# A change to a kernel

A Trainium2 kernel in raw Bass. Each change is traced through the code before it is run; then its result is given, and at the end why.

## The inputs

From the reference program:

~~~python
D_MODEL = 1024
BATCH = 1
SEQ = 512
DEPTH = 1
MIX_WIDTH = D_MODEL
N_BRANCH = 3
CONV_A_K = 3
CONF_K = 31
CHUNK = 128
SGU_HEADS = 8
SGU_HEAD_DIM = MIX_WIDTH // SGU_HEADS
D_FF = 4 * D_MODEL
EPS = 1e-6
IN_COLS = 3 * MIX_WIDTH + 2 * MIX_WIDTH + 2 * MIX_WIDTH + N_BRANCH * D_MODEL
SPLITS = tuple(int(s) for s in np.cumsum([MIX_WIDTH] * 7 + [D_MODEL] * 2))
kernel_name = "hybrid_conv_sgu_gated_block"
_drawn_inputs = setup_inputs
def setup_inputs(seed: int = 0) -> dict:
    key = jax.random.key(seed)
    ks = jax.random.split(key, 24)
    n = jax.random.normal
    f32 = jnp.float32
    def gain(k, shape):
        return 1.0 + 0.05 * n(k, shape, f32)
    return {
        "x": n(ks[0], (BATCH, SEQ, D_MODEL), f32),
        "norm_mix_pre": gain(ks[1], (DEPTH, D_MODEL)),
        "norm_mix_post": gain(ks[2], (DEPTH, D_MODEL)),
        "norm_ffn_pre": gain(ks[3], (DEPTH, D_MODEL)),
        "norm_ffn_post": gain(ks[4], (DEPTH, D_MODEL)),
        "w_in": n(ks[5], (DEPTH, D_MODEL, IN_COLS), f32) * D_MODEL ** -0.5,
        "conv_a_w": n(ks[6], (DEPTH, CONV_A_K, MIX_WIDTH), f32) * CONV_A_K ** -0.5,
        "conf_dw_w": n(ks[7], (DEPTH, CONF_K, MIX_WIDTH), f32) * CONF_K ** -0.5,
        "conf_dw_b": 0.02 * n(ks[8], (DEPTH, MIX_WIDTH), f32),
        "conf_ln_g": gain(ks[9], (DEPTH, MIX_WIDTH)),
        "conf_ln_b": 0.02 * n(ks[10], (DEPTH, MIX_WIDTH), f32),
        "sgu_ln_g": gain(ks[11], (DEPTH, MIX_WIDTH)),
        "sgu_ln_b": 0.02 * n(ks[12], (DEPTH, MIX_WIDTH), f32),
        "sgu_ws": n(ks[13], (DEPTH, SGU_HEADS, CHUNK, CHUNK), f32) * CHUNK ** -0.5,
        "sgu_b": 1.0 + 0.1 * n(ks[14], (DEPTH, SGU_HEADS, CHUNK), f32),
        "w_branch": n(ks[15], (DEPTH, N_BRANCH, MIX_WIDTH, D_MODEL), f32) * MIX_WIDTH ** -0.5,
        "w_out": n(ks[16], (DEPTH, D_MODEL, D_MODEL), f32) * D_MODEL ** -0.5,
        "w_ff1": n(ks[17], (DEPTH, D_MODEL, D_FF), f32) * D_MODEL ** -0.5,
        "w_ff2": n(ks[18], (DEPTH, D_FF, D_MODEL), f32) * D_FF ** -0.5,
    }
def setup_inputs(seed=0):
    import zlib
    import numpy as np
    out = dict(_drawn_inputs(seed))
    spreads = {}
    factors = {'conf_dw_b': 4.471,
     'conf_ln_g': 2.931,
     'conf_ln_b': 8.0,
     'sgu_ln_g': 4.687,
     'sgu_ln_b': 8.0}
    for name, (base, spread) in spreads.items():
        noise = np.random.default_rng([zlib.crc32(name.encode()), seed]).standard_normal(out[name].shape)
        drawn = base * np.exp(spread * noise) if base else spread * noise
        out[name] = __import__('jax').numpy.asarray(drawn.astype(out[name].dtype))
    for name, factor in factors.items():
        out[name] = (out[name] * factor).astype(out[name].dtype)
    return out
~~~

## The kernel

This version passes the check below. Parts that the changes do not touch are left out, as marked.

~~~python
from contextlib import ExitStack
import concourse.bass as bass
from concourse import mybir
F32 = mybir.dt.float32
F32R = mybir.dt.float32r
ALU = mybir.AluOpType
ACT = mybir.ActivationFunctionType
P = 128
D = 1024
SEQ = 512
KT = D // P
CH = SEQ // P
# ... lines 13 to 16 left out
QUARTERS = 4
# ... lines 18 to 21 left out
RAW = 2
# ... lines 23 to 39 left out
U_OUT = U_GATE + 3 * 2 * KT
U_FF = U_OUT + KT
HALF_T = SEQ // 2
UP, DOWN = 0, 1
ORDER = ((1, 2, 5, 3, 6, 7, 4), (5, 1, 2, 3, 6, 7, 4))
PER_BLOCK = 2 * len(ORDER[UP])
PER_QUARTER = 2 * PER_BLOCK
UNITS = U_FF + QUARTERS * PER_QUARTER
BLOCK_UNITS = KT
SET_OF = {1: "11", 2: "12", 4: "22", 5: "22-21", 3: "21+12-11-22", 6: "21-22-11", 7: "11-21"}
# ... lines 50 to 93 stand in the diff
    return 6 if product == 2 else up_bank(q, product)
ON_TOP_OF = {6: 1, 7: 6, 4: 7, 3: 5}
ADDS = {1: (1, 0, 1), 2: (1, 0, 1), 5: (0, 1, -1), 3: (1, 1, -1), 6: (1, 1, -1), 7: (0, 1, -1), 4: (0, 0, 1)}
FIRST_SUMS = tuple((0, product) for product in (5, 1, 3, 4))
def is_read(q, product):
    return product != 2 or q == QUARTERS - 1
def sums_after(q, product, t):
    earlier = sum(2 * is_read(p, n) for p in range(q) for n in ORDER[DOWN])
    for n in ORDER[DOWN]:
# ... lines 103 to 112 left out
N_OWN, N_NEXT = sum(TAPS_OWN), sum(TAPS_NEXT)
# ... lines 114 to 118 left out
class Count:
    def __init__(self, first, i=None, per=0):
        self.first, self.i, self.per = first, i, per
    def plus(self, n):
        return Count(self.first + n, self.i, self.per)
    def times(self, n, more=0):
        here = n * self.first + more
        return here if self.i is None else self.i * (n * self.per) + here
    @property
    def ring(self):
        return self.first % RING
    @property
    def raw(self):
        return self.first % RAW
    def loads(self):
        here = 16 * (self.first // RAW + 1)
# ... lines 135 to 140 stand in the diff
            place[name] = -(-nc.sbuf_base // 32) * 32
            return ctx.enter_context(nc.sbuf_tensor(name, shape, dt))
        def over(name, shape, first, skip=0, dt=F32):
            return nc.alloc_sbuf_tensor_at(name, shape, dt, offset=place[first] + 4 * skip)
        def sem(name):
            return ctx.enter_context(nc.semaphore(name))
        raw = sb("raw", [P, RAW, D])
        w_hi = sb("w_hi", [P, RING, D], F32R)
        w_lo = sb("w_lo", [P, RING, D], F32R)
# ... lines 150 to 155 left out
        wide = sb("wide", [P, CH * D])
# ... lines 157 to 160 left out
        row = [glu_flat[:, n * D:(n + 1) * D] for n in range(3)]
        weighted = glu_flat[:, 3 * D:4 * D]
# ... lines 163 to 191 left out
        ps = ctx.enter_context(nc.psum_tensor("ps", [P, 8, 512], F32))
        raw_v = over("raw_v", [P, 2, D], "v_tile")
        raw_d = over("raw_d", [P, 2, D], "conf", 2 * D)
        slots = [raw[:, 0, :], raw[:, 1, :], raw_v[:, 0, :], raw_v[:, 1, :], weighted, row[2],
                 row[0], row[1], raw_d[:, 0, :], raw_d[:, 1, :]]
        def set_over(name, first, skip=0, many=4):
            return over(name, [P, many, CH, HALF_T], first, skip * D, dt=F32R)
# ... lines 199 to 208 left out
        for name, n in H_SLOT.items():
            hs_hi[name], hs_lo[name] = (h_hi[:, n], h_lo[:, n]) if n < 4 else (h22_hi[:, 0], h22_lo[:, 0])
        def plain(name, first, skip=0):
            return over(name, [P, CH, HALF_T], first, skip * D)
# ... lines 213 to 215 left out
        h_of = {"22": plain("h22", "duo"), "21": plain("h21", "y_a"), "11": plain("h11", "conf", 0),
                "12": plain("h12", "conf", 1)}
        back = over("back", [P, CH, D], "b_hi")
        end = over("end", [P, 4, D], "b_lo")
# ... lines 220 to 227 stand in the diff
        table_ready = sem("table_ready")
        xt_loaded = [sem(f"xt_loaded{n}") for n in range(len(X_LOADS))]
        half_loaded = sem("half_loaded")
        half_hi = sem("half_hi")
# ... lines 232 to 241 left out
        w_lo_ready = sem("w_lo_ready")
# ... lines 243 to 245 left out
        sumsq_ready = sem("sumsq_ready")
# ... lines 247 to 264 left out
        a_step = sem("a_step")
# ... lines 266 to 269 left out
        spatial_done = sem("spatial_done")
        u_ready = sem("u_ready")
        s_step = sem("s_step")
# ... lines 273 to 291 left out
        y_c_lo = sem("y_c_lo")
        block_done = sem("block_done")
        mixed_in = sem("mixed_in")
# ... lines 295 to 298 left out
        mixed_kept = [sem(f"mixed_kept{n}") for n in range(CH)]
# ... lines 300 to 315 left out
        def block_whole(engine, c, half, before, first_unit):
            if c < CH - 1:
                engine.wait_ge(block_done, before + BLOCKS.index((c, half)) + 1)
            else:
                engine.wait_ge(unit_done, first_unit + CH * (half + 1))
        block = ctx.enter_context(nc.Block())
        @block.sync
        def _(sp):
            def load(unit, slot):
                sp.dma_start(raw[:, slot, :], units_d[unit]).then_inc(raw_loaded[slot], 16)
            def x_load(c):
                sp.dma_start(resid[:, c, :], x_d[c * P:(c + 1) * P, :]).then_inc(x_loaded[c], 16)
            def xt_load(n):
                ks = X_LOADS[n]
                sp.dma_start(xt[:, ks[0]:ks[-1] + 1, :], xt_d[ks[0]:ks[-1] + 1].rearrange("k p t -> p k t")
                             ).then_inc(xt_loaded[n], 16)
            sp.dma_start(raw[:, 0, 0:HALF], units_d[0, :, 0:HALF]).then_inc(half_loaded, 16)
            sp.dma_start(raw[:, 0, HALF:], units_d[0, :, HALF:]).then_inc(raw_loaded[0], 16)
# ... lines 334 to 336 left out
            for u in range(RAW, 3 * RAW):
                sp.wait_ge(w_lo_ready, u - RAW + 1)
                load(u, u % RAW)
                if u == RAW:
                    xt_load(4)
                elif u < 2 * RAW + 1:
                    for c in range(CH // 2):
                        x_load(CH // 2 * (u - RAW - 1) + c)
            sp.dma_start(cols[:, :, :], cols_d).then_inc(cols_loaded, 16)
            with sp.Fori(3, U_FF // RAW) as i:
# ... lines 347 to 413 stand in the diff
            sp.dma_start(end_row, rows_d[ROW_FFN_POST:ROW_FFN_POST + 1, :].to_broadcast([P, D])
                         ).then_inc(end_row_loaded, 16)
            sp.dma_start(back[:, :, :], kept_d.rearrange("(c p) n -> p c n", p=P)).then_inc(back_loaded, 16)
            for n, c in enumerate(FINAL):
                for half in range(2):
                    sp.wait_ge(out_ready, 2 * n + half + 1)
                    w = slice(half * HALF, (half + 1) * HALF)
                    sp.dma_start(out_d[c * P:(c + 1) * P, w], by_token[:, c, w]).then_inc(out_stored, 16)
            sp.wait_ge(out_stored, 16 * 2 * CH)
        @block.gpsimd
        def _(pool):
            nc.gpsimd.memset(power[:, :], -0.5).then_inc(consts_ready, 1)
            nc.gpsimd.memset(ident[:, :], 0.0).then_inc(consts_ready, 1)
            nc.gpsimd.memset(mean_of[:, :], 1.0 / D).then_inc(consts_ready, 1)
# ... lines 428 to 433 left out
            def inverse_rms(n, column, second=None):
                nonlocal steps
                pool.wait_ge(sumsq_ready, max(column, second or 0) + 1)
                other = 0.0 if second is None else sumsq[:, second:second + 1]
                nc.gpsimd.tensor_scalar(meansq[:, n:n + 1], sumsq[:, column:column + 1], other, EPS,
                                        ALU.add, ALU.add).then_inc(meansq_step, 1)
# ... lines 440 to 445 left out
            def load_spatial(j, slot):
                pool.dma_start(ws_raw[:, slot, :], ws_d[j]).then_inc(spatial_loaded[slot], 16)
                pool.dma_start(bs_row[:, slot, :],
                               bs_d[j:j + 1, :].to_broadcast([P, P])).then_inc(spatial_loaded[slot], 16)
            def mask_spatial(slot, loads):
                pool.wait_ge(spatial_loaded[slot], loads)
                nc.gpsimd.affine_select(out=ws_raw[:, slot, :], in_=ws_raw[:, slot, :],
# ... lines 453 to 456 left out
            pool.wait_ge(bn_ready, 3 * CH)
            nc.gpsimd.tensor_scalar(v_rstd[:, 0, :], mv[:, :, 1], 1.0, EPS, ALU.mult,
                                    ALU.add).then_inc(v_rstd_ready, 1)
# ... lines 460 to 470 stand in the diff
                    pool.wait_ge(s_step, 3 * KT)
                    nc.gpsimd.tensor_copy(u_act[:, :], conf[:, j, :]).then_inc(chan_sum, 1)
                else:
                    pool.wait_ge(chan_sum, j)
                    nc.gpsimd.tensor_tensor(u_act[:, :], u_act[:, :], conf[:, j, :],
                                            ALU.add).then_inc(chan_sum, 1)
            for j in range(1, KT):
                pool.wait_ge(squared, j + 1)
                if j > 1:
# ... lines 480 to 516 stand in the diff
                nc.gpsimd.tensor_scalar(meansq[:, 3 * CH + n:3 * CH + n + 1],
                                        sumsq[:, 4 * CH + first:4 * CH + first + 1], EPS, 0.0,
                                        ALU.add, ALU.add).then_inc(meansq_step, 1)
        @block.scalar
        def _(act):
            def copy_hi(dst, src, scale=1.0):
                return nc.scalar.activation(dst, src, ACT.Copy, scale=scale)
            def split_hi(u, into=None, free=True):
                act.wait_ge(raw_loaded[u.raw], u.loads())
                if free and u.first >= RING:
                    act.wait_ge(unit_done, u.times(1, 1 - RING))
                copy_hi(w_hi[:, u.ring, :] if into is None else into,
# ... lines 529 to 541 stand in the diff
            def after(u):
                act.wait_ge(unit_done, u.times(1, 1))
            def sum_squares(n, src, dump):
                nc.scalar.activation(dump, src, ACT.Square, scale=1 / ROOT_D,
                                     accum_out=sumsq[:, n:n + 1]).then_inc(sumsq_ready, 1)
# ... lines 547 to 560 left out
            act.wait_ge(raw_loaded[0], 16)
# ... lines 562 to 570 left out
            for n in range(2 * CH):
                u = Count(U_V + n)
                after(u)
                for c in SUMSQ_BEFORE.get(n, ()):
# ... lines 575 to 577 left out
                    if c >= 2:
                        act.wait_ge(sumsq_ready, c - 1)
# ... lines 580 to 585 left out
                xn_hi(NORMED_BEHIND.get(n, ()))
                if n % CH == CH - 1:
                    half = n // CH
                    for c in range(CH):
                        act.wait_ge(rstd_ready, c + 1)
# ... lines 591 to 603 stand in the diff
                act.wait_ge(glu_ready, j.times(1, 1))
                nc.scalar.activation(conf[:, tile, :], glu[:, tile, 0:SEQ], ACT.Identity,
                                     bias=cols[:, tile, COL_CONF_B:COL_CONF_B + 1],
                                     scale=cols[:, tile, COL_CONF:COL_CONF + 1]
                                     ).then_inc(tap0_ready, 1)
                if j.first:
                    act.wait_ge(spatial_done, j.times(1))
                act.wait_ge(v_normed, CH)
                nc.scalar.activation(v_tile[:, :, :], by_token[:, :, bass.ds(j.times(P), P)],
                                     ACT.Copy).then_inc(v_tile_ready, 1)
                after(u.plus(2))
                if j.first:
                    act.wait_ge(prod_ready, j.times(1))
                nc.scalar.activation(h_copy, ps[:, 2, :], ACT.Copy).then_inc(h_copied, 1)
# ... lines 618 to 623 stand in the diff
                nc.scalar.activation(y_a[:, :], prod[:, 0:SEQ], ACT.Copy,
# ... lines 625 to 630 stand in the diff
                if j.first:
                    act.wait_ge(s_step, j.times(3))
                nc.scalar.activation(u_act[:, :], ps[:, 5, :],
                                     ACT.Gelu_apprx_tanh).then_inc(u_ready, 1)
                split_hi(u.plus(5 + RING))
                act.wait_ge(s_step, j.times(3, 3))
                copy_hi(c_hi[:, tile, :], y_s[:, :]).then_inc(y_s_hi, 1)
            for b in range(2):
                mix_tile(Count(U_MIX + PER_TILE * b), Count(b), b)
            with act.Fori(0, KT // 2 - 1) as i:
                for b in range(2):
                    mix_tile(Count(U_MIX + PER_TILE * (2 + b), i, 2 * PER_TILE), Count(2 + b, i, 2), b)
            def gate(u, n, b):
                after(u)
                if n.first >= 2:
# ... lines 646 to 682 left out
            act.wait_ge(y_c_lo, KT)
            act.dma_start(resid[:, :, :], x_d.rearrange("(c p) n -> p c n", p=P)).then_inc(x_again, 16)
            for n, r in enumerate((ROW_MIX_POST, ROW_FFN_PRE)):
                act.dma_start(row[n], rows_d[r:r + 1, :].to_broadcast([P, D])).then_inc(rows_again, 16)
# ... lines 687 to 703 left out
            def x_turned(c):
                for g in range(2):
                    act.wait_ge(turned, 2 * c + g + 1)
                    src = ps[:, 2 * c + g, :].rearrange("p (k t) -> p k t", k=CH)
                    if c < 2:
                        name = ("11", "12")[g]
                        dst = x_of[name][:, :, part(c)]
                        nc.scalar.activation(dst, src, ACT.Copy).then_inc(x_copied, 1)
                        act.wait_ge(x_copied, 2 * c + g + 1)
                        copy_hi(xs_hi[name][:, :, part(c)], dst).then_inc(x_hi_ready, 1)
                    elif g == 0:
                        nc.scalar.activation(x_of["21"][:, :, part(c)], src, ACT.Copy).then_inc(x_copied, 1)
                    else:
                        copy_hi(xs_hi["22"][:, :, part(c)], src).then_inc(x_hi_ready, 1)
                if c >= 2:
                    if c == 2:
                        act.wait_ge(block_done, len(BLOCKS) - 2)
                    if c == 3:
                        act.wait_ge(unit_done, U_FF)
# ... lines 723 to 727 left out
            for c in range(CH):
# ... lines 729 to 738 left out
                act.wait_ge(mixed_in, 4 * c + 3)
# ... lines 740 to 743 left out
            def done(q, f, product, h):
                act.wait_ge(unit_done, ff_unit(q, f, product, h) + 1)
# ... lines 746 to 749 left out
            def keep(q, product, name, h=None):
                bank = up_bank(q, product)
                if h is None:
                    dst, src = h_of[name][:, :, :], ps[:, bank:bank + 2, :]
                    src = src.rearrange("p b (e t) -> p (b e) t", e=2)
                else:
                    dst = h_of[name][:, 2 * h:2 * h + 2, :]
                    src = ps[:, bank + h, :].rearrange("p (e t) -> p e t", e=2)
                nc.scalar.activation(dst, src, ACT.Copy).then_inc(kept, 1)
# ... lines 759 to 765 left out
            for q in range(QUARTERS):
# ... lines 767 to 783 left out
                if q == 0:
                    act.wait_ge(x_lo_ready, 8)
                    act.wait_ge(mixed_in, 4 * CH)
# ... lines 787 to 832 left out
                for product in ORDER[DOWN]:
# ... lines 834 to 843 left out
                    for n, (c, half) in enumerate(SQUARES):
# ... lines 845 to 847 left out
                        if n >= 2:
                            act.wait_ge(sumsq_ready, 4 * CH + n - 1)
                        sum_squares(4 * CH + n, by_token[:, c, half * HALF:(half + 1) * HALF],
                                    ps[:, 4 + n % 2, :])
                        if (c, 1 - half) in SQUARES[:n]:
                            last = 3 * CH + FINAL.index(c)
                            act.wait_ge(sumsq_ready, 4 * CH + n + 1)
# ... lines 855 to 858 left out
        def _(dve):
# ... lines 860 to 864 left out
            def split_lo(u, into=None, hi=None):
                dve.wait_ge(w_hi_ready, u.times(1, 1))
                lo(w_lo[:, u.ring, :] if into is None else into, raw[:, u.raw, :],
                   w_hi[:, u.ring, :] if hi is None else hi).then_inc(w_lo_ready, 1)
            def ff_lo(u, into=None, hi=None):
                dve.wait_ge(w_hi_ready, u + 1)
                lo(w_lo[:, u % RING, :] if into is None else into, slots[ff_slot(u)],
                   w_hi[:, u % RING, :] if hi is None else hi).then_inc(w_lo_ready, 1)
# ... lines 873 to 885 left out
            lo(w_lo[:, 0, HALF:], raw[:, 0, HALF:], w_hi[:, 0, HALF:]).then_inc(w_lo_ready, 1)
# ... lines 887 to 924 left out
            def conf_taps(tile, first, many, before):
                for n in range(many):
# ... lines 927 to 929 left out
                    nc.vector.scalar_tensor_tensor(
                        out=conf[:, tile, :], in0=glu[:, tile, k:k + SEQ],
                        scalar=cols[:, tile, COL_CONF + k:COL_CONF + k + 1], in1=conf[:, tile, :],
                        op0=ALU.mult, op1=ALU.add).then_inc(conf_tap, 1)
            def mix_tile(u, j, b, first):
# ... lines 935 to 972 left out
                for k in range(1, CONV_A):
                    if k > 1:
                        dve.wait_ge(a_step, j.times(3, k - 1))
                    nc.vector.scalar_tensor_tensor(
                        out=y_a[:, :], in0=prod[:, k:k + SEQ],
                        scalar=cols[:, tile, COL_A + k:COL_A + k + 1], in1=y_a[:, :],
                        op0=ALU.mult, op1=ALU.add).then_inc(a_step, 1)
                after(u.plus(4))
                dve.wait_ge(a_step, j.times(3, 2))
                nc.vector.tensor_tensor(y_a[:, :], ps[:, 4, :], y_a[:, :], ALU.mult).then_inc(a_step, 1)
# ... lines 983 to 988 left out
                dve.wait_ge(spatial_done, j.times(1, 1))
                nc.vector.scalar_tensor_tensor(out=bias[:, :], in0=ps[:, 7, 0:P],
                                               scalar=cols[:, tile, COL_SGU_B:COL_SGU_B + 1],
                                               in1=bs_row[:, b, :], op0=ALU.mult,
                                               op1=ALU.add).then_inc(s_step, 1)
                dve.wait_ge(s_step, j.times(3, 1))
                by_chunk = "p (c t) -> p c t"
                nc.vector.scalar_tensor_tensor(out=y_s[:, :].rearrange(by_chunk, c=CH),
# ... lines 997 to 999 left out
                                               op0=ALU.mult, op1=ALU.add).then_inc(s_step, 1)
                dve.wait_ge(u_ready, j.times(1, 1))
                dve.wait_ge(s_step, j.times(3, 2))
                nc.vector.tensor_tensor(y_s[:, :], y_s[:, :], u_act[:, :], ALU.mult).then_inc(s_step, 1)
# ... lines 1004 to 1008 left out
            with dve.Fori(0, KT // 2 - 1) as i:
                for b in range(2):
                    mix_tile(Count(U_MIX + PER_TILE * (2 + b), i, 2 * PER_TILE), Count(2 + b, i, 2), b,
                             first=False)
            last = KT - 1
            conf_taps(last, 1 + N_OWN, N_NEXT, lambda n: KT * N_OWN + last * N_NEXT + n)
            def add_branch(u, n, j, b, first=False):
                after(u.plus(1))
                dve.wait_ge(gate_ready, n.times(1, 1))
                into = merged[:, j.times(1), :] if first else y_a[:, :]
# ... lines 1019 to 1023 left out
                if not first:
                    dve.wait_ge(gated, n.times(1, 1))
                    nc.vector.tensor_tensor(merged[:, j.times(1), :], merged[:, j.times(1), :],
                                            y_a[:, :], ALU.add).then_inc(merged_ready, 1)
# ... lines 1028 to 1041 left out
            for j in range(KT):
# ... lines 1043 to 1050 left out
                if j == 5:
                    dve.wait_ge(stat_done, 2)
                    nc.vector.tensor_scalar(y_s[:, :], ps[:, 5, :], EPS, None, ALU.add).then_inc(var_step, 1)
# ... lines 1054 to 1066 left out
                for t in SILU_TILES.get(j, ()):
                    dve.wait_ge(y_c_hi, t + 1)
                    lo(b_lo[:, t, :], nrm[:, t, :], b_hi[:, t, :], 0.5).then_inc(y_c_lo, 1)
# ... lines 1070 to 1084 left out
            def x_lo(name, done, at=slice(0, HALF_T)):
                dve.wait_ge(x_hi_ready, done)
                lo(xs_lo[name][:, :, at], x_of[name][:, :, at], xs_hi[name][:, :, at]).then_inc(x_lo_ready, 1)
            def x_turned(c):
# ... lines 1089 to 1092 left out
                src = ps[:, 2 * c + 1, :].rearrange("p (k t) -> p k t", k=CH)
                dve.wait_ge(x_copied, c + 3)
                dve.wait_ge(x_hi_ready, 2 * c + 1)
                dve.wait_ge(mixed_kept[0], 16)
                dve.wait_ge(sumsq_ready, CH + 3)
                nc.vector.tensor_tensor(x_of["22-21"][:, :, part(c)], src, x_of["21"][:, :, part(c)],
                                        ALU.subtract).then_inc(x_diff, 1)
                lo(xs_lo["22"][:, :, part(c)], src, xs_hi["22"][:, :, part(c)]).then_inc(x_lo_ready, 1)
# ... lines 1101 to 1103 left out
            for c in range(CH):
                if c == CH - 1:
                    x_turned(c - 1)
                for half in range(2):
                    w = slice(half * HALF, (half + 1) * HALF)
                    dve.wait_ge(sumsq_ready, CH + 3 * c + half + 1)
                    nc.vector.tensor_tensor(by_token[:, c, w], ps[:, 2 * c + half, :], row[0][:, w],
                                            ALU.mult).then_inc(mixed_in, 1)
                dve.wait_ge(rstd_ready, CH + 2 * c + 1)
                dve.wait_ge(mixed_in, 4 * c + 2)
                nc.vector.scalar_tensor_tensor(out=resid[:, c, :], in0=by_token[:, c, :],
                                               scalar=rstd[:, CH + 2 * c:CH + 2 * c + 1],
                                               in1=resid[:, c, :], op0=ALU.mult,
                                               op1=ALU.add).then_inc(mixed_in, 1)
                dve.wait_ge(mixed_in, 4 * c + 3)
                nc.vector.tensor_tensor(by_token[:, c, :], resid[:, c, :], row[1],
                                        ALU.mult).then_inc(mixed_in, 1)
                if 0 < c < CH - 1:
                    x_turned(c - 1)
                if c == CH - 1:
                    ff_lo(U_FF + 2)
                dve.wait_ge(rstd_ready, CH + 2 * c + 2)
                dve.wait_ge(mixed_in, 4 * c + 4)
# ... lines 1127 to 1129 left out
                for n in {CH - 2: (0, 1), CH - 1: (3,)}.get(c, ()):
                    ff_lo(U_FF + n)
            def minus(dst, first, second):
                return nc.vector.scalar_tensor_tensor(out=dst[:, :, :], in0=first[:, :, :], scalar=-1.0,
                                                      in1=second[:, :, :], op0=ALU.mult, op1=ALU.subtract)
            def done(q, f, product, h):
                dve.wait_ge(unit_done, ff_unit(q, f, product, h) + 1)
            def split_behind(q, f, product, h):
# ... lines 1138 to 1148 stand in the diff
                    at, src = h_of[name][:, :, :], ps[:, bank:bank + 2, :].rearrange("p b (e t) -> p (b e) t", e=2)
                else:
                    at = h_of[name][:, 2 * h:2 * h + 2, :]
                    src = ps[:, bank + h, :].rearrange("p (e t) -> p e t", e=2)
                nc.vector.tensor_tensor(at, src, at, ALU.add).then_inc(joined, 1)
            def set_lo(q, name):
                dve.wait_ge(set_hi_ready, len(H_ORDER) * q + H_ORDER.index(name) + 1)
                lo(hs_lo[name], h_of[SOURCE[name]][:, :, :], hs_hi[name]).then_inc(set_lo_ready, 1)
            def difference(q, n, first, second):
                nc.vector.tensor_tensor(h_of[first if n == 1 else second][:, :, :], h_of[first][:, :, :],
                                        h_of[second][:, :, :], ALU.subtract).then_inc(hidden_diff, 1)
            def half_of(n_half):
                return slice(n_half * HALF, (n_half + 1) * HALF)
            def add_product(q, product, t):
                m_half, n_half, sign = ADDS[product]
                if sums_after(q, product, t) > 2:
                    dve.wait_ge(mlp_sum, sums_after(q, product, t) - 2)
                y = by_token[:, 2 * m_half + t, half_of(n_half)]
                src = ps[:, down_bank(q, product) + t, :]
                if (q, product) in FIRST_SUMS:
                    nc.vector.tensor_scalar(y, src, float(sign), None, ALU.mult).then_inc(mlp_sum, 1)
# ... lines 1170 to 1175 left out
            def finish(n, halves=(0, 1)):
# ... lines 1177 to 1182 left out
                for half in halves:
                    nc.vector.scalar_tensor_tensor(out=by_token[:, c, half_of(half)],
# ... lines 1185 to 1187 left out
                                                   op1=ALU.add).then_inc(out_ready, 1)
            for q in range(QUARTERS):
# ... lines 1190 to 1204 left out
                done(q, UP, 2, 1)
                if q == 0:
                    split_behind(q, UP, 2, 1)
                dve.wait_ge(kept, 5 * q + 2)
# ... lines 1209 to 1222 stand in the diff
                    nc.vector.tensor_tensor(x_of["11-21"][:, :, :], x_of["11"][:, :, :], x_of["21"][:, :, :],
                                            ALU.subtract).then_inc(x_diff, 1)
                if q:
                    set_lo(q, "22")
# ... lines 1227 to 1274 left out
                minus(h_of["12"], h_of["11"], h_of["12"]).then_inc(hidden_diff, 1)
                if q == 0:
                    dve.wait_ge(turned, 2 * CH)
                for n, product in enumerate(ORDER[DOWN]):
# ... lines 1279 to 1291 stand in the diff
                    if q == QUARTERS - 1 and product == 7:
                        dve.wait_ge(out_weighted, 4)
                        finish(0)
                    if q == QUARTERS - 1 and product == 4:
# ... lines 1296 to 1300 left out
                    done(q, DOWN, product, 1)
                    if is_read(q, product) and product != 5:
                        add_product(q, product, 1)
                    for h in range(2):
                        if q == QUARTERS - 1 and product == 6:
                            dve.wait_ge(mlp_sum, sums_after(q, product, 1))
                            weigh(2 + h, 1)
                        split_behind(q, DOWN, product, h)
# ... lines 1309 to 1311 left out
                    if q < QUARTERS - 1:
# ... lines 1313 to 1326 left out
        def _(pe):
# ... lines 1328 to 1334 left out
            def ready(u):
                pe.wait_ge(w_lo_ready, u.times(1, 1))
# ... lines 1337 to 1360 left out
            def turn(n, c, banks):
                pe.wait_ge(normed, n + 1)
                for g in range(2):
                    for k in range(4):
                        at = (4 * g + k) * P
# ... lines 1366 to 1425 left out
            with pe.Fori(0, KT // 2) as i:
                for b in range(2):
# ... lines 1428 to 1436 left out
                    mm.then_inc(spatial_done, 1)
# ... lines 1438 to 1457 left out
            channel_unit(first_gate.plus(1), b_hi, b_lo, 1, lambda k: pe.wait_ge(y_c_lo, k + 1))
# ... lines 1459 to 1488 left out
            def down_tile(q, product, t):
                hi, low = hs_hi[SET_OF[product]], hs_lo[SET_OF[product]]
                again = on(product) or (product == 2 and q > 0)
                at = slice(t * P, (t + 1) * P)
# ... lines 1493 to 1517 left out
            for q in range(QUARTERS):
# ... lines 1519 to 1525 left out
                for product in ORDER[DOWN]:
                    for h in range(2):
                        ready(Count(ff_unit(q, DOWN, product, h)))
                    pe.wait_ge(set_lo_ready, len(H_ORDER) * q + H_ORDER.index(SET_OF[product]) + 1)
# ... lines 1530 to 1576 left out
~~~

## The check

Each version is built for the chip and then run in the instruction-level simulator with its race detector on. The run must end, and the outputs must be finite and agree with the reference within bounds. A version can fail by a data race, a semaphore race, a deadlock, NaN or inf, wrong values, a read of memory that it has not written, or a refusal by the build. The simulator fills memory that was never written with NaN and refuses most reads of bytes that still belong to an earlier tile.

## Change 1, to the kernel above

~~~diff
--- before.py
+++ after.py
@@ -50,44 +50,30 @@
 X_DONE = {"11": 4, "12": 4, "22": 7, "22-21": 8, "21+12-11-22": 9, "21-22-11": 10, "11-21": 11}
 H_ORDER = ("22", "22-21", "11", "12", "21+12-11-22", "21-22-11", "11-21")
 H_SLOT = {"22": 4, "22-21": 0, "11-21": 0, "11": 1, "21-22-11": 1, "12": 2, "21+12-11-22": 3}
-LOADED = {1: (0, 0), 2: (1, 0), 3: (1, 1), 5: (0, 0)}
-ADDED = {5: (0, 1), 6: (1, 1), 4: (1, 0), 7: (0, 1)}
+PLAIN = {1: (0, 0), 2: (1, 0), 3: (1, 1)}
+SUMS = (5, 7, 6, 4)
+FIRST_BLOCK = {5: (0, 0), 7: (1, 1), 6: (1, 1), 4: (1, 0)}
+SECOND_BLOCK = {5: (0, 1), 7: (0, 1)}
+SUM_ON_TOP = {6: 5, 4: 6}
+MATRICES = 2 * QUARTERS
 SLOTS = 10
-def slot_of(f, product):
-    return {1: 0, 2: 2, 3: 6, 7: 6}.get(product, 8 if f == DOWN else 4)
+SUM_BYTES = 8192
 def ff_unit(q, f, product, h):
     return U_FF + q * PER_QUARTER + f * PER_BLOCK + 2 * ORDER[f].index(product) + h
 def piece_of(u):
     q, n = divmod(u - U_FF, PER_QUARTER)
     f, n = divmod(n, PER_BLOCK)
     return q, f, ORDER[f][n // 2], n % 2
-def stands_alone(u):
-    return piece_of(u)[:3] == (QUARTERS - 1, DOWN, 7)
-def is_loaded(u):
-    return piece_of(u)[2] in LOADED or stands_alone(u)
-def by_dma(u):
-    return piece_of(u)[2] in (5, 6, 4) or stands_alone(u)
 def ff_slot(u):
-    _, f, product, h = piece_of(u)
-    return (4 if stands_alone(u) else slot_of(f, product)) + h
-def earlier_in_slot(u):
-    return [v for v in range(U_FF, u) if ff_slot(v) == ff_slot(u)]
+    return (u - U_FF) % SLOTS
 def ff_loads(u):
-    many = sum(is_loaded(v) for v in earlier_in_slot(u))
-    return 16 * (U_FF // RAW + 2 * many + 1 if ff_slot(u) < RAW else many + 1)
-def side_loads(q, f):
-    return 16 * (U_FF // RAW + 2 * (2 * q + f) + 2)
-def sums_beside(q, f, h):
-    return 2 * (2 * q + f) + h + 1
-def sums_in_slot(u):
-    return 16 * (sum(by_dma(v) for v in earlier_in_slot(u)) + 1)
-def source(u, added=False):
-    q, f, product, h = piece_of(u)
-    k_half, n_half = (ADDED if added else LOADED)[3 if not added and stands_alone(u) else product]
-    if f == DOWN:
-        k_half = 1 - k_half
-    at = 2 * (2 * k_half + n_half) if f == UP else CH * n_half + 2 * k_half
-    return U_FF + (2 * q + f) * BLOCK_UNITS + at + h
+    many = (u - U_FF) // SLOTS + 1
+    return 16 * (U_FF // RAW + many if ff_slot(u) < RAW else many)
+def block_at(f, block):
+    k_half, n_half = block
+    return 2 * (2 * k_half + n_half) if f == UP else CH * n_half + 2 * (1 - k_half)
+def sum_at(product):
+    return 2 * SUMS.index(product)
 def up_bank(q, product):
     return 4 if product == 2 else 2 * (q % 2) if product in (1, 6, 7, 4) else 2 - 2 * (q % 2)
 def down_bank(q, product):
@@ -135,6 +121,7 @@
         return here if self.i is None else self.i * (16 * self.per // RAW) + here
 def build(nc, x_d, xt_d, gain_d, units_d, cols_d, rows_d, ws_d, bs_d, out_d):
     kept_d = nc.dram_tensor("mixed_kept", (SEQ, D), F32, kind="Internal").ap()
+    sums_d = nc.dram_tensor("weight_sums", (MATRICES * BLOCK_UNITS, P, D), F32, kind="Internal").ap()
     with ExitStack() as ctx:
         place = {}
         def sb(name, shape, dt=F32):
@@ -220,8 +207,10 @@
         end_row = end[:, 0, :]
         last_weighted = {2: end[:, 1, :], 3: end[:, 2, :], 0: end[:, 3, :], 1: over("end_a", [P, D], "a_hi")}
         raw_loaded = [sem(f"raw_loaded{n}") for n in range(SLOTS)]
-        summed = sem("summed")
-        raw_added = [sem(f"raw_added{n}") for n in range(SLOTS)]
+        first_copied = [sem(f"first_copied{f}") for f in range(2)]
+        two_summed = [sem(f"two_summed{f}") for f in range(2)]
+        three_summed = [sem(f"three_summed{f}") for f in range(2)]
+        four_summed = [sem(f"four_summed{f}") for f in range(2)]
         x_loaded = [sem(f"x_loaded{n}") for n in range(CH)]
         x_again = sem("x_again")
         gain_loaded = sem("gain_loaded")
@@ -347,67 +336,45 @@
                 for slot in range(RAW):
                     sp.wait_ge(w_lo_ready, i * RAW + (slot - RAW + 1))
                     load(i * RAW + slot, slot)
-            def ff_load(q, f, product, halves=(0, 1)):
-                for h in halves:
-                    u = ff_unit(q, f, product, h)
-                    slot = ff_slot(u)
-                    if earlier_in_slot(u) and slot < RAW:
-                        sp.wait_ge(summed, sums_beside(q, f, h) - 2)
-                    elif earlier_in_slot(u):
-                        sp.wait_ge(w_lo_ready, earlier_in_slot(u)[-1] + 1)
-                    elif slot < 2:
-                        sp.wait_ge(w_lo_ready, u - RAW + 1)
-                    elif slot < 4:
-                        sp.wait_ge(spatial_done, KT)
-                        sp.wait_ge(a_step, 3 * KT)
-                        sp.wait_ge(s_step, 3 * KT)
-                    elif slot < 6:
-                        sp.wait_ge(y_c_lo, KT)
-                    elif slot < 8:
-                        sp.wait_ge(mixed_in, 4 * CH)
-                    else:
-                        sp.wait_ge(mixed_kept[CH - 2 + h], 16)
-                        sp.wait_ge(sumsq_ready, 4 * CH)
-                    sp.dma_start(slots[slot], units_d[source(u)]).then_inc(raw_loaded[slot], 16)
-            def side_load(q, f):
-                for h in range(2):
-                    sp.wait_ge(w_lo_ready, ff_unit(q, f, 1, h) + 1)
-                    sp.dma_start(slots[h], units_d[source(ff_unit(q, f, 7, h), added=True)]
-                                 ).then_inc(raw_loaded[h], 16)
-            ff_load(0, UP, 1)
-            ff_load(0, UP, 2)
-            ff_load(0, UP, 5)
+            def ff_load(u):
+                q, f, product, h = piece_of(u)
+                slot = ff_slot(u)
+                if u - U_FF >= SLOTS:
+                    sp.wait_ge(w_lo_ready, u - SLOTS + 1)
+                elif slot < 2:
+                    sp.wait_ge(w_lo_ready, u - RAW + 1)
+                elif slot < 4:
+                    sp.wait_ge(spatial_done, KT)
+                    sp.wait_ge(a_step, 3 * KT)
+                    sp.wait_ge(s_step, 3 * KT)
+                elif slot < 6:
+                    sp.wait_ge(y_c_lo, KT)
+                elif slot < 8:
+                    sp.wait_ge(mixed_in, 4 * CH)
+                else:
+                    sp.wait_ge(mixed_kept[CH - 2 + h], 16)
+                    sp.wait_ge(sumsq_ready, 4 * CH)
+                if product in PLAIN:
+                    src = units_d[U_FF + (2 * q + f) * BLOCK_UNITS + block_at(f, PLAIN[product]) + h]
+                else:
+                    src = sums_d[(2 * q + f) * BLOCK_UNITS + sum_at(product) + h]
+                sp.dma_start(slots[slot], src).then_inc(raw_loaded[slot], 16)
+            for n in range(4):
+                ff_load(U_FF + n)
+            for f in range(2):
+                sp.wait_ge(two_summed[f], 32 * QUARTERS)
+                sp.wait_ge(three_summed[f], 16 * QUARTERS)
+                sp.wait_ge(four_summed[f], 16 * QUARTERS)
+            for n in range(4, 6):
+                ff_load(U_FF + n)
             for c in range(CH):
                 if c == CH - 1:
-                    ff_load(0, UP, 3)
+                    for n in range(6, 8):
+                        ff_load(U_FF + n)
                 sp.wait_ge(mixed_in, 4 * c + 4)
                 sp.dma_start(kept_d[c * P:(c + 1) * P, :], resid[:, c, :]).then_inc(mixed_kept[c], 16)
-            side_load(0, UP)
-            def behind_sums(q, f, product):
-                u = ff_unit(q, f, product, 1)
-                sp.wait_ge(raw_added[ff_slot(u)], sums_in_slot(u))
-            for q in range(QUARTERS):
-                if q == 1:
-                    behind_sums(0, DOWN, 6)
-                if q:
-                    for product in (5, 1, 2, 3):
-                        if product == 1:
-                            ff_load(q, UP, 1, (0,))
-                            behind_sums(q - 1, DOWN, 4)
-                            ff_load(q, UP, 1, (1,))
-                        else:
-                            ff_load(q, UP, product)
-                    side_load(q, UP)
-                for product in (5, 1, 2, 3):
-                    if q == 0 and product == 5:
-                        behind_sums(0, UP, 6)
-                    elif q == 0 and product == 1:
-                        behind_sums(0, DOWN, 5)
-                    ff_load(q, DOWN, product)
-                if q < QUARTERS - 1:
-                    side_load(q, DOWN)
-                else:
-                    ff_load(q, DOWN, 7)
+            for u in range(U_FF + 8, UNITS):
+                ff_load(u)
             sp.wait_ge(unit_done, ff_unit(QUARTERS - 1, UP, 4, 1) + 1)
             for c in range(CH):
                 sp.wait_ge(mixed_kept[c], 16)
@@ -460,11 +427,37 @@
             pool.wait_ge(v_rstd_ready, 1)
             nc.gpsimd.tensor_tensor(v_rstd[:, 1, :], v_rstd[:, 0, :], power[:, :],
                                     ALU.pow).then_inc(v_rstd_ready, 1)
+            def sum_of(m, product):
+                at = m * BLOCK_UNITS + sum_at(product)
+                return sums_d[at:at + 2].rearrange("h p n -> (h p) n")
+            def two_blocks(m):
+                q, f = divmod(m, 2)
+                pool.wait_ge(first_copied[f], 16 * len(SUMS) * (q + 1))
+                for product, block in SECOND_BLOCK.items():
+                    at = U_FF + m * BLOCK_UNITS + block_at(f, block)
+                    pool.dma_start(sum_of(m, product), units_d[at:at + 2].rearrange("h p n -> (h p) n"),
+                                   accum_op=ALU.add, max_dma_last_dim=SUM_BYTES).then_inc(two_summed[f], 16)
+            def three_blocks(m):
+                q, f = divmod(m, 2)
+                pool.wait_ge(two_summed[f], 32 * (q + 1))
+                pool.dma_start(sum_of(m, 6), sum_of(m, 5), accum_op=ALU.add, max_dma_last_dim=SUM_BYTES).then_inc(three_summed[f], 16)
+            def four_blocks(m):
+                q, f = divmod(m, 2)
+                pool.wait_ge(three_summed[f], 16 * (q + 1))
+                pool.dma_start(sum_of(m, 4), sum_of(m, 6), accum_op=ALU.add, max_dma_last_dim=SUM_BYTES).then_inc(four_summed[f], 16)
             for j in range(KT):
                 if j >= 2:
                     pool.wait_ge(s_step, 3 * (j - 1))
                     load_spatial(j, j % 2)
                 mask_spatial(j % 2, 32 * (j // 2 + 1))
+                if j >= 2:
+                    four_blocks(j - 2)
+                if j >= 1:
+                    three_blocks(j - 1)
+                two_blocks(j)
+            four_blocks(MATRICES - 2)
+            three_blocks(MATRICES - 1)
+            four_blocks(MATRICES - 1)
             for j in range(KT):
                 pool.wait_ge(conf_tap, KT * (N_OWN + N_NEXT) + N_LATE * (j + 1))
                 if j == 0:
@@ -480,37 +473,9 @@
                     pool.wait_ge(sq_sum, j - 1)
                 nc.gpsimd.tensor_tensor(nrm[:, 0, :], nrm[:, 0, :], nrm[:, j, :],
                                         ALU.add).then_inc(sq_sum, 1)
-            def add_block(q, f, product, halves=(0, 1)):
-                for h in halves:
-                    u = ff_unit(q, f, product, h)
-                    slot = ff_slot(u)
-                    if is_loaded(u):
-                        pool.wait_ge(raw_loaded[slot], ff_loads(u))
-                    else:
-                        pool.wait_ge(w_lo_ready, earlier_in_slot(u)[-1] + 1)
-                    pool.dma_start(slots[slot], units_d[source(u, added=True)],
-                                   accum_op=ALU.add).then_inc(raw_added[slot], 16)
             for c in range(CH):
-                if c == CH - 1:
-                    add_block(0, UP, 5)
                 inverse_rms(CH + 2 * c, CH + 3 * c, CH + 3 * c + 1)
                 inverse_rms(CH + 2 * c + 1, CH + 3 * c + 2)
-            for q in range(QUARTERS):
-                add_block(q, UP, 6)
-                if q:
-                    add_block(q, UP, 4)
-                else:
-                    for h in range(2):
-                        add_block(0, UP, 4, (h,))
-                        add_block(0, DOWN, 5, (h,))
-                if q == QUARTERS - 1:
-                    add_block(q, DOWN, 7)
-                add_block(q, DOWN, 6)
-                if q < QUARTERS - 1:
-                    add_block(q + 1, UP, 5)
-                add_block(q, DOWN, 4)
-                if q < QUARTERS - 1:
-                    add_block(q + 1, DOWN, 5)
             for n, c in enumerate(FINAL):
                 first = min(SQUARES.index((c, half)) for half in range(2))
                 pool.wait_ge(sumsq_ready, 4 * CH + first + 1)
@@ -529,13 +494,7 @@
                         raw[:, u.raw, :]).then_inc(w_hi_ready, 1)
             def ff_hi(u, into=None, free=True):
                 slot = ff_slot(u)
-                q, f, product, h = piece_of(u)
-                if by_dma(u):
-                    act.wait_ge(raw_added[slot], sums_in_slot(u))
-                elif product == 7:
-                    act.wait_ge(summed, sums_beside(q, f, h))
-                else:
-                    act.wait_ge(raw_loaded[slot], ff_loads(u))
+                act.wait_ge(raw_loaded[slot], ff_loads(u))
                 if free:
                     act.wait_ge(unit_done, u + 1 - RING)
                 copy_hi(w_hi[:, u % RING, :] if into is None else into, slots[slot]).then_inc(w_hi_ready, 1)
@@ -591,13 +550,23 @@
                         nc.scalar.activation(by_token[:, c, half * HALF:(half + 1) * HALF],
                                              ps[:, half * CH + c, :], ACT.Gelu_apprx_tanh,
                                              scale=rstd[:, c:c + 1]).then_inc(v_ready, 1)
+            def copy_first(j, f, product):
+                source = j.times(BLOCK_UNITS, U_FF + block_at(f, FIRST_BLOCK[product]))
+                into = j.times(BLOCK_UNITS, sum_at(product))
+                act.dma_start(sums_d[bass.ds(into, 2)].rearrange("h p n -> (h p) n"),
+                              units_d[bass.ds(source, 2)].rearrange("h p n -> (h p) n")
+                              ).then_inc(first_copied[f], 16)
             def mix_tile(u, j, b):
                 tile = j.times(1)
+                if j.first >= 2:
+                    act.wait_ge(first_copied[b], Count(j.first // 2, j.i, 1).times(16 * len(SUMS)))
+                copy_first(j, b, 5)
                 after(u)
                 if j.first:
                     act.wait_ge(glu_ready, j.times(1))
                 nc.scalar.activation(th, ps[:, 0, :], ACT.Tanh, scale=0.5).then_inc(th_ready, 1)
                 split_hi(u.plus(RING))
+                copy_first(j, b, 7)
                 after(u.plus(1))
                 split_hi(u.plus(1 + RING))
                 act.wait_ge(cols_scaled, 1)
@@ -618,6 +587,7 @@
                 split_hi(u.plus(2 + RING))
                 after(u.plus(3))
                 split_hi(u.plus(3 + RING))
+                copy_first(j, b, 6)
                 act.wait_ge(prod_ready, j.times(1, 1))
                 if j.first:
                     act.wait_ge(y_a_lo, j.times(1))
@@ -625,6 +595,7 @@
                                      scale=cols[:, tile, COL_A:COL_A + 1]).then_inc(a_tap0, 1)
                 after(u.plus(4))
                 split_hi(u.plus(4 + RING))
+                copy_first(j, b, 4)
                 act.wait_ge(a_step, j.times(3, 3))
                 copy_hi(b_hi[:, tile, :], y_a[:, :]).then_inc(y_a_hi, 1)
                 after(u.plus(5))
@@ -1138,11 +1109,6 @@
                 u = ff_unit(q, f, product, h) + RING
                 if u < UNITS:
                     ff_lo(u)
-            def sum_beside(q, f, h):
-                slot = slots[slot_of(f, 7) + h]
-                dve.wait_ge(raw_loaded[h], side_loads(q, f))
-                dve.wait_ge(w_lo_ready, ff_unit(q, f, 3, h) + 1)
-                nc.vector.tensor_tensor(slot, slot, slots[h], ALU.add).then_inc(summed, 1)
             def join(q, product, name, h=None):
                 bank = up_bank(q, product)
                 if h is None:
@@ -1209,14 +1175,10 @@
                 join(q, 2, "22")
                 if q:
                     split_behind(q, UP, 2, 1)
-                    for h in range(2):
-                        sum_beside(q, UP, h)
                 done(q, UP, 5, 0)
                 split_behind(q, UP, 5, 0)
                 if q == 0:
                     x_lo("21-22-11", 10)
-                    for h in range(2):
-                        sum_beside(q, UP, h)
                 done(q, UP, 5, 1)
                 split_behind(q, UP, 5, 1)
                 if q == 0:
@@ -1279,13 +1241,9 @@
                     dve.wait_ge(tile_done, len(ORDER[DOWN]) * q + n + 1)
                     if is_read(q, product) and product != 5:
                         add_product(q, product, 0)
-                    if product == 3 and q < QUARTERS - 1:
-                        sum_beside(q, DOWN, 1)
                     last_set = {1: "21+12-11-22", 2: "21-22-11", 3: "11-21"}.get(product)
                     if last_set:
                         set_lo(q, last_set)
-                    if product == 2 and q < QUARTERS - 1:
-                        sum_beside(q, DOWN, 0)
                     if q == QUARTERS - 1 and product == 6:
                         for c in (2, 3):
                             weigh(c, 0)
~~~

### Trace

1. Hunks in order.
- Tables: `PLAIN`, `SUMS`, `FIRST_BLOCK`, `SECOND_BLOCK`; `ff_slot` becomes round-robin over 10 slots; new `ff_loads`, `block_at`, `sum_at`.
- New DRAM tensor `sums_d`, 64 units.
- `summed`, `raw_added` replaced by `first_copied`, `two_summed`, `three_summed`, `four_summed`, two each.
- Sync: one `ff_load(u)` per unit, from `units_d` or `sums_d`.
- Pool: accumulating DRAM-to-DRAM DMAs in the spatial loop; `add_block` removed.
- Scalar: for its slot's data `ff_hi` waits on `raw_loaded` only; four `copy_first` DMAs per `mix_tile`.
- Vector: `sum_beside` and its calls removed.

2. Do the sums hold the old values? In block names (k_half, n_half), the old slots held: product 5 = (0,0)+(0,1); 6 = slot of 5 plus (1,1); 4 = that plus (1,0); 7 = (1,1) plus (0,1). The new ones: 5 = first (0,0) plus second (0,1); 7 = (1,1)+(0,1); 6 = (1,1) plus sum 5; 4 = (1,0) plus sum 6. `block_at` repeats the old `at`, with `1 - k_half` for DOWN. The values agree term by term.

3. Do the indices match? `j.times(8, more)` is `i*16 + 8*j.first + more`, so tile j addresses matrix m = j, with `f = b = j % 2`, as `divmod(m, 2)` gives. `sum_at` gives 0, 2, 4, 6 for 5, 7, 6, 4. The last write is m=7, units 62..63 of 64. All four pairs of every matrix are first written by `copy_first`, so no unwritten byte is read by address.

4. `first_copied[b]` counts. Each tile posts 4×16 = 64. The scalar wait is `Count(1, i, 1).times(64)` = 64i+64: i=0 (tiles 2, 3) waits 64, i=2 (tiles 6, 7) waits 192. The scalar engine therefore issues tile j's copies only after all of tile j-2's have landed, and its own wait has one way of being met.

5. Can pool's `first_copied[f] >= 64*(q+1)` be filled by a later tile? Tile j+2's copies start only after the count has reached 64(q+1) from tile j and earlier, through the wait of step 4. At the moment the value is first reached, only those DMAs have posted. That wait in `mix_tile` closes it.

6. `two_summed[f]`. Pool order at j=0: `two_blocks(0)`. j=1: `three_blocks(0)` waits `two_summed[0] >= 32`, then `two_blocks(1)`. j=2: `four_blocks(0)`, `three_blocks(1)`, `two_blocks(2)`. `two_blocks(2)` posts to `two_summed[0]` only after pool itself waited for 32 at j=1. In general `two_blocks(m+2)` follows `three_blocks(m)`. Final value 128 = `32 * QUARTERS`.

7. `three_summed[f]`. `three_blocks(m+2)` is issued at j=m+3; `four_blocks(m)` waited for `16*(q+1)` at j=m+2. The tail runs four(6), three(7), four(7); three(7) follows four(5), issued at j=7, which waited for three(5). One DMA per semaphore is in flight. Final value 64.

8. `four_summed[f]`. Nobody waits on `four_summed[0]` between its four increments, from four(0), four(2), four(4) and four(6). The only wait is sync's `16 * QUARTERS` = 64, the full total, which requires all four to have landed. The Trainium skill, DMA: Bandwidth & Descriptors, warns of shared semaphores at partial counts; no partial count is waited on here. Their destinations differ by matrix.

9. Accumulate hazards. The same page says an accumulating DMA must wait for any earlier access to its bytes. two(m) writes sums 5 and 7 after `first_copied`. three(m) reads 5 after `two_summed` and writes 6, whose copy is covered by the earlier `first_copied` wait on pool. four(m) reads 6 after `three_summed` and writes 4. Each destination element is named once. Sync reads `sums_d` first at unit U_FF+4 (UP order 1, 2, 5), after the six full waits.

10. Slots by hand, n = u - U_FF. n=0..9 take slots 0..9 with first-use waits; n=8, 9 have h=0, 1, as `mixed_kept[CH-2+h]` expects. The old first loads into slots 0–7 were the same units with the same waits; slots 8, 9 keep their waits but are now filled for UP product 6. For n≥10 the wait `w_lo_ready >= u-9` means the lo split of u-10 is done, and `ff_lo` waited for its hi. `ff_loads`: n=0 gives 16(U_FF/2+1), n=10 gives 16(U_FF/2+2), n=12 gives 32, n=111 (slot 1) gives 16(U_FF/2+12). One increment per load, one load in flight per slot. Unit 0's first half goes to `half_loaded`, so `raw_loaded[0]` stands at 16·U_FF/2 beforehand.

11. Deadlock in the mix phase? At j pool waits `first_copied` for tile j's fourth copy, issued after `after(u.plus(4))`. Tile j needs mask(j), issued before that wait. Tile j+1's spatial matmul needs mask(j+1), which follows two(j) and depends only on tile j. Pool's `s_step >= 3(j-1)` is two tiles back. The chain advances; the PE lines of the spatial step are left out.

12. Deadlock at sync's sum waits? They follow loads n=0..3 and need only the mix phase, which does not depend on anything sync issues afterwards. Then n=4, 5, `mixed_kept` 0..2, n=6, 7 (waiting `mixed_in >= 16`), and `mixed_kept[3]`, in the old order. Loads n=8, 9 wait `mixed_kept[2+h]` and `sumsq_ready >= 16`, which sync formerly met for DOWN product 5. Whether scalar reaches `ff_hi(U_FF+8)` only after those sum-squares is set by lines left out; the printed `sumsq_ready` indices up to CH+3c+2 = 15 belong to the `for c` loop that precedes the quarter loop, which agrees.

13. Late aliases. Slots 4–7 lie in `glu_flat`, 2–3 over `v_tile`, 8–9 over `conf` at 2D, past `h11` and `h12` at skips 0 and 1. The old code kept reloading all of them through the last quarter, and the ending uses `back`, `end`, `end_a`. `rows_again` writes row[0], row[1] before `mixed_in` reaches 16, which guards slots 6, 7. The removed `raw_added` and `summed` waits guarded only removed writes; vector's read of a slot follows `w_hi_ready`, which follows `raw_loaded`.

14. Legality. Accumulation is issued from GpSimd, as the skill's DMA page requires; dtypes are F32 on both sides. The scalar copies are plain, 256 rows of 4 KiB, with register offsets inside `act.Fori`; sync already indexes `units_d` by a loop register. Each sum is a contiguous 1 MiB, cut at 8192 bytes = 2048 elements, about 128 descriptor pairs. Semaphores fall by three. The Trainium skill does not say whether `max_dma_last_dim`, a DRAM-destination accumulate or eight more register offsets per loop body are accepted by the builder.

15. Weighing. Values, indices and counts agree; every partial wait has one source, and no cycle appears. The residual risk is a builder refusal in step 14, then detector strictness over shared DMA semaphores. The riskiest new access is sync's read of `sums_d`, closed by `sp.wait_ge(four_summed[f], 16 * QUARTERS)` and its two companions. The forecast is a pass.

Verdict before the run: it passes the check (chance of passing: 66 in 100).

### Result

The version passed the check.

## Why change 1 passed

A near version was refused by the build:

~~~text
AssertionError: dma_start(accum_op=add): each DMA descriptor would accumulate 16384 source elements, over the DGE compute engine's limit of 2048 (NEURON_ISA_TPB_DMA_MAX_CCE_ELEMENT); on TRN2 such a descriptor aborts, hangs or returns wrong sums. Pass max_dma_last_dim=8192 (bytes) or smaller to split the rows.
  line 1531, in kernel: build(nc, *ins, out)
  line 389, in build: @block.gpsimd
  line 456, in _: two_blocks(j)
  line 437, in two_blocks: pool.dma_start(sum_of(m, product), units_d[at:at + 2].rearrange("h p n -> (h p) n"),
~~~

From that version to this one:

~~~diff
--- before.py
+++ after.py
@@ -58,4 +58,5 @@
 MATRICES = 2 * QUARTERS
 SLOTS = 10
+SUM_BYTES = 8192
 def ff_unit(q, f, product, h):
     return U_FF + q * PER_QUARTER + f * PER_BLOCK + 2 * ORDER[f].index(product) + h
@@ -436,13 +437,13 @@
                     at = U_FF + m * BLOCK_UNITS + block_at(f, block)
                     pool.dma_start(sum_of(m, product), units_d[at:at + 2].rearrange("h p n -> (h p) n"),
-                                   accum_op=ALU.add).then_inc(two_summed[f], 16)
+                                   accum_op=ALU.add, max_dma_last_dim=SUM_BYTES).then_inc(two_summed[f], 16)
             def three_blocks(m):
                 q, f = divmod(m, 2)
                 pool.wait_ge(two_summed[f], 32 * (q + 1))
-                pool.dma_start(sum_of(m, 6), sum_of(m, 5), accum_op=ALU.add).then_inc(three_summed[f], 16)
+                pool.dma_start(sum_of(m, 6), sum_of(m, 5), accum_op=ALU.add, max_dma_last_dim=SUM_BYTES).then_inc(three_summed[f], 16)
             def four_blocks(m):
                 q, f = divmod(m, 2)
                 pool.wait_ge(three_summed[f], 16 * (q + 1))
-                pool.dma_start(sum_of(m, 4), sum_of(m, 6), accum_op=ALU.add).then_inc(four_summed[f], 16)
+                pool.dma_start(sum_of(m, 4), sum_of(m, 6), accum_op=ALU.add, max_dma_last_dim=SUM_BYTES).then_inc(four_summed[f], 16)
             for j in range(KT):
                 if j >= 2:
~~~

The tightest place is the size of one descriptor in the three accumulating GpSimd DMAs of `two_blocks`, `three_blocks` and `four_blocks`. Each adds two units, `sums_d[at:at + 2]`, 256 rows of 1024 fp32, contiguous in DRAM. The rule is in the Trainium skill, DMA: Bandwidth & Descriptors: the inline unit that adds during a DMA handles at most 2048 elements on trn2. The near version's message gives the same limit and what follows past it on the chip: an abort, a hang or wrong sums.

The near version passed only `accum_op=ALU.add`. The builder made descriptors of 16384 elements, eight times the limit, and refused at the first such call, `pool.dma_start(sum_of(m, product), ...)` in `two_blocks`. This version adds `max_dma_last_dim=SUM_BYTES` to all three calls: 8192 bytes / 4 = 2048 elements, exactly the limit. The removed `add_block` also accumulated without that argument; its destination was a slot of `[P, D]`, whose partition rows of 1024 elements likely bounded each descriptor.

Ordering, the other risk, is held by `act.wait_ge(first_copied[b], ...)` in `mix_tile`, by pool's waits on `first_copied`, `two_summed` and `three_summed`, and by sync's full-count waits before its first read of `sums_d`. Behaviour on a chip: not run.

The trace in hindsight. Steps 5 to 9 closed the ordering. Step 14 computed 8192 bytes = 2048 elements but did not set it against the skill's 2048-element limit, the check that decides this case, and left the argument as a doubt. Step 13 holds on the aliases: the old code reloaded all of those slots through the last quarter. It is inexact in "guarded only removed writes": sync's `summed` wait in the old `ff_load` held a load into slots 0 and 1 behind a read by `sum_beside`, which is removed too, so the conclusion stands. Step 14 miscounts in "eight more register offsets per loop body": the body gains eight `copy_first` DMAs, each with `source` and `into`, sixteen offsets in all. The other counts recheck. Steps 10 (U_FF, RING), 11 and 12 rested on left-out lines. The result settles that the builder accepts `max_dma_last_dim`, a DRAM-destination accumulate and the register offsets, and that the run ends without a reported race.

To carry over. When an accumulating DMA moves to operands that are contiguous in DRAM on both sides, work out the elements per descriptor and compare them with the 2048 limit; for fp32, `max_dma_last_dim` must be at most 8192 bytes.
